# Two-layer transformer block with several attention branches and squared-ReLU feed-forward

A Trainium2 kernel in raw Bass, and a series of changes to it. Each change is traced through the code, then its result is given.

The kernel streams weight units into SBUF, splits each into a high part on ACT and a low part on DVE, and multiplies them on PE into the `acc` banks. Attention runs as a software pipeline over items, one head and one 128-row tile each: PE computes scores, DVE adds the bias and takes the maximum, ACT exponentiates, PE transposes, DVE copies the transpose, PE multiplies by the values, and ACT scales the result out. The L and PT buffers have two slots, the P buffer has three, and `aux` banks 0 to 3 hold the scores, transposes and products. Counting semaphores such as `sc_done`, `l_done`, `p_done`, `pt_done`, `ptc_done`, `pv_done` and `y_done` order the stages, with item numbers running on through the three attention loops. Weight units are placed between items by the `between` callbacks of each engine.

## The inputs

The reference program's inputs, by name, type and shape:

~~~text
x: float32 [1, 256, 1024]
mem: float32 [1, 256, 1024]
w_in: float32 [1, 1024, 3080]
b_fgt: float32 [1, 8]
rel_bias: float32 [1, 8, 257]
g_fox_out: float32 [1, 512]
g_chk_out: float32 [1, 512]
w_out: float32 [1, 1024, 1024]
g_mix_pre: float32 [1, 1024]
g_mix_post: float32 [1, 1024]
g_mem_kv: float32 [1, 1024]
w_mq: float32 [1, 1024, 1024]
w_mk: float32 [1, 1024, 1024]
w_mv: float32 [1, 1024, 1024]
w_mo: float32 [1, 1024, 1024]
g_mem_pre: float32 [1, 1024]
g_mem_post: float32 [1, 1024]
w_ff1: float32 [1, 1024, 4096]
w_ff2: float32 [1, 4096, 1024]
g_ff_pre: float32 [1, 1024]
g_ff_post: float32 [1, 1024]
norm_mix_g_2: float32 [1, 1024]
w_in_2: float32 [1, 1024, 8280]
conv_w_2: float32 [1, 4, 3072]
a_log_2: float32 [1, 8]
dt_bias_2: float32 [1, 8]
gdn_norm_g_2: float32 [1, 128]
q_norm_g_2: float32 [1, 128]
k_norm_g_2: float32 [1, 128]
w_out_2: float32 [1, 1024, 1024]
norm_mlp_g_2: float32 [1, 1024]
w_mlp_up_2: float32 [1, 1024, 4096]
w_mlp_down_2: float32 [1, 4096, 1024]
~~~

## The kernel

This version passes the check below. Parts that the changes do not touch are left out, as marked.

~~~python
from contextlib import ExitStack
import numpy as np
import concourse.bass as bass
from concourse import mybir
F32 = mybir.dt.float32
F32R = mybir.dt.float32r
ALU = mybir.AluOpType
ACT = mybir.ActivationFunctionType
AX_X = mybir.AxisListType.X
P = 128
S = 256
NT = S // P
D = 1024
KC = D // P
EPS = 1e-6
NEG = -1e30
FH, FD = 8, 64
DFOX = FH * FD
CHUNK, MAX_REL = 64, 128
MH, MD = 4, 256
FF = 4096
GH, GD = 8, 128
AH, AKV, AD = 8, 2, 128
IH, ID = 8, 64
TOPK = 64
ROPE_THETA = 500000.0
AR, IR = AD // 8, ID // 8
RAW_SLOTS = 3
SPLIT_SLOTS = 2
AHEAD = SPLIT_SLOTS - 1
C_ID, C_CAUSAL, C_ZERO, C_SEL, C_DMASK = 0, 128, 384, 640, 648
C_LEVEL = C_DMASK + P
LEVELS = 7
C_COS = C_LEVEL + LEVELS * P
C_SIN = C_COS + NT * AR
C_ICOS = C_SIN + NT * AR
C_ISIN = C_ICOS + NT * IR
N_CONST = C_ISIN + NT * IR
O_FQ, O_FK, O_FV, O_F, O_CQ, O_CK, O_CV = 0, 512, 1024, 1536, 1544, 2056, 2568
O_QKV, O_Z, O_GAB, O_AQ, O_AKV, O_IQ, O_IKW, O_GA, O_GB = 0, 3072, 4096, 4112, 5136, 5648, 6160, 6232, 7256
# ... lines 41 to 58 left out
def rel_rows(rel_bias):
    idx = np.clip(P + np.arange(P)[:, None] - np.arange(S)[None, :], -MAX_REL, MAX_REL) + MAX_REL
    return np.ascontiguousarray(np.transpose(rel_bias[0][:, idx], (1, 0, 2)))
V_GAIN, V_NARROW = 0, 8 * KC
V_BC8 = V_NARROW + KC * 96
V_HEAD = V_BC8 + 24
V_CONV = V_HEAD + 3 * P
N_SMALL = V_CONV + 24 * 4
def small_inputs(a):
    def chunks(g):
        return g.reshape(-1, P).T
    def rows(wgt, c0, n):
        return wgt[0][:, c0:c0 + n].reshape(KC, P, n).transpose(1, 0, 2)
    gains = [a["g_mem_kv"], a["g_mix_pre"], np.concatenate([a["g_fox_out"], a["g_chk_out"]], 1), a["g_mem_pre"],
# ... lines 73 to 78 left out
def weight_units(w):
    units, of = [], {}
    def rows(name, c0, n, k0, kc):
        return w[name][0, k0 * P:(k0 + kc) * P, c0:c0 + n].rearrange("(c p) n -> p c n", p=P)
    def group(tag, form, name, c0, ncol, kchunks=KC):
        ids = []
        if form == "B":
# ... lines 86 to 132 left out
    def __init__(self):
        self.seen = {}
    def wait(self, eng, sem, k=1):
        key = (id(eng), id(sem))
        self.seen[key] = self.seen.get(key, 0) + k
        eng.wait_ge(sem, self.seen[key])
def build_program(nc, w, consts, small, rel, out):
    units, of = weight_units(w)
    NU = len(units)
    ctx = ExitStack()
    with ctx:
        def sb(name, shape, dt=F32, at=ctx):
            return at.enter_context(nc.sbuf_tensor("s_" + name, shape, dt))
        def sem(name):
            return ctx.enter_context(nc.semaphore(name))
        w_raw = [sb(f"w_raw{i}", [P, 2048]) for i in range(RAW_SLOTS)]
        w_hi = [sb(f"w_hi{i}", [P, 2048], F32R) for i in range(SPLIT_SLOTS)]
        w_lo = [sb(f"w_lo{i}", [P, 2048], F32R) for i in range(SPLIT_SLOTS)]
        h_hi = sb("h_hi", [P, KC, S], F32R)
        h_lo = sb("h_lo", [P, KC, S], F32R)
        x = sb("x", [P, NT, D])
        xn = sb("xn", [P, NT, D])
        cst = sb("cst", [P, N_CONST])
        sm = sb("sm", [P, N_SMALL])
        gcol = sm[:, V_GAIN:V_NARROW].rearrange("p (j c) -> p j c", c=KC)
        ws_raw = sm[:, V_NARROW:V_BC8].rearrange("p (c n) -> p c n", c=KC)
        bc8 = sm[:, V_BC8:V_HEAD].rearrange("p (j h) -> p j h", h=8)
        ghead = sm[:, V_HEAD:V_CONV].rearrange("p (j d) -> p j d", d=P)
        gpost = sb("gpost", [P, D])
        ws_hi = sb("ws_hi", [P, KC, 96], F32R)
        ws_lo = sb("ws_lo", [P, KC, 96], F32R)
        stat = sb("stat", [P, 64])
        rstd = sb("rstd", [P, 64])
        nmax = sb("nmax", [P, 56])
        rsum = sb("rsum", [P, 56])
        rinv = sb("rinv", [P, 56])
        half = sb("half", [P, 32])
        junk = sb("junk", [P, 512])
        sel_l = sb("sel_l", [104, 8, S])
        sel_a = sb("sel_a", [104, S])
        sel_r = sb("sel_r", [104, S])
        cum = sb("cum", [8, S])
        gate8 = sb("gate8", [P, 8, 16])
        def softmax_buffers(at, tag):
            return (sb("L" + tag, [P, 2, S], at=at), sb("P" + tag, [P, 3, S], at=at), sb("PT" + tag, [P, 2, NT, P], at=at))
        conv_h = sb("conv_h", [P, 24, 4])
        hsum = sb("hsum", [P, 80])
        hrms = sb("hrms", [P, 80])
        gq4 = sb("gq4", [P, P])
        r1 = ExitStack()
        bufs1 = softmax_buffers(r1, "1")
        mqT = sb("mqT", [P, KC, S], at=r1)
        fqT, fkT = mqT[:, 0:4, :], mqT[:, 4:8, :]
        fv = sb("fv", [P, NT, 512], at=r1)
        cqT = sb("cqT", [P, 4, S], at=r1)
        ckT = sb("ckT", [P, 4, S], at=r1)
        cv = sb("cv", [P, NT, 512], at=r1)
        relb = sb("relb", [P, FH, S], at=r1)
        y = sb("y", [P, NT, D], at=r1)
        mem = y
        mkT = sb("mkT", [P, KC, S], at=r1)
        mv = sb("mv", [P, NT, D], at=r1)
        m_hi = sb("m_hi", [P, KC, S], F32R, at=r1)
        m_lo = sb("m_lo", [P, KC, S], F32R, at=r1)
        r1.close()
        r2 = ExitStack()
        hid_hi = sb("hid_hi", [P, FF // P, S], F32R, at=r2)
        hid_lo = sb("hid_lo", [P, FF // P, S], F32R, at=r2)
        hid_r = sb("hid_r", [P, 2, 512], at=r2)
        hid_v = sb("hid_v", [P, 2, 512], at=r2)
        r2.close()
        a0 = ExitStack()
        qkvT = sb("qkvT", [P, 24, S], at=a0)
        b0 = ExitStack()
        bufs2 = softmax_buffers(b0, "2")
        aqT = sb("aqT", [P, AH, S], at=b0)
        akT = sb("akT", [P, AKV, S], at=b0)
        av = sb("av", [P, NT, AKV * AD], at=b0)
        selb = sb("selb", [P, NT, S], at=b0)
        score = sb("score", [P, NT, S], at=b0)
        work = junk[:, 0:S]
        top8 = sb("top8", [P, 8], at=b0)
        relu_i = sb("relu_i", [P, 2, S], at=b0)
        aqk = sb("aqk", [P, NT, AH + AKV, AD], at=b0)
        iqk = sb("iqk", [P, NT, IH + 2, ID], at=b0)
        iw = sb("iw", [P, NT, IH], at=b0)
        iqkT = sb("iqkT", [P, IH // 2 + 1, S], at=b0)
        rope_t = sb("rope_t", [P, 4, (AH + AKV) * AR], at=b0)
        cin = sb("cin", [P, 2, 2, 3 + S], at=b0)
        conv_t = sb("conv_t", [P, S], at=b0)
        tanh_c = sb("tanh_c", [P, 2, 512], at=b0)
        b0.close()
        b1 = ExitStack()
        khat = sb("khat", [P, NT, GH, GD], at=b1)
        kb = sb("kb", [P, NT, GH, GD], at=b1)
        qh = sb("qh", [P, NT, GH, GD], at=b1)
        vb = sb("vb", [P, NT, GH, GD], at=b1)
        kbg = sb("kbg", [P, GH, GD], at=b1)
        kdec = sb("kdec", [P, GH, GD], at=b1)
# ... lines 232 to 236 left out
        APT = sb("APT", [P, NT, GH, 2, P], at=b2)
        DT = sb("DT", [P, NT, GH, P], at=b2)
# ... lines 239 to 255 left out
        acc = [ctx.enter_context(nc.psum_tensor(f"acc{i}", [P, 512], F32)) for i in range(4)]
        aux = [ctx.enter_context(nc.psum_tensor(f"aux{i}", [P, 512], F32)) for i in range(4)]
# ... lines 258 to 262 left out
        ss_done, rstd_done, xn_done, nt_tr, nt_hi, nt_lo = [sem(n) for n in (
            "ss_done", "rstd_done", "xn_done", "nt_tr", "nt_hi", "nt_lo")]
        ws_hi_done, ws_lo_done, ws_mm = sem("ws_hi_done"), sem("ws_lo_done"), sem("ws_mm")
        set_done, rel_done = sem("set_done"), sem("rel_done")
        gate_v, gate_a, gate_tr, gate_ct, sel_done = [sem(n) for n in ("gate_v", "gate_a", "gate_tr", "gate_ct", "sel_done")]
        ev = sem("ev")
        sc_done, l_done, p_done, pt_done, ptc_done, pv_done, rinv_done, y_done = [sem(n) for n in (
            "sc_done", "l_done", "p_done", "pt_done", "ptc_done", "pv_done", "rinv_done", "y_done")]
        post_tmp, x_done, relu_done, hid_hi_done, hid_lo_done = [sem(n) for n in (
            "post_tmp", "x_done", "relu_done", "hid_hi_done", "hid_lo_done")]
# ... lines 273 to 285 left out
        r_mm, r_copied, qs_mm, qs_done, o_mm, o_done, o_ss, o_rms, merged_done = [sem("out_" + n) for n in (
            "r_mm", "r_copied", "qs_mm", "qs_done", "o_mm", "o_done", "o_ss", "o_rms", "merged")]
        def ident():
            return cst[:, C_ID:C_ID + P]
        N = Count()
        NTS = ["mem", "mix", "y", "mpre", "memo", "ff"]
        GAIN = {"mem": 0, "mix": 1, "y": 2, "mpre": 3, "memo": None, "ff": 4, "mix2": 5, "merged": None, "mlp2": 6}
        XN = {"mem": y, "memo": y}
        SOURCE = {"mem": y, "y": y, "memo": y}
        def unit_hi(act, u):
            act.wait_ge(w_loaded[u % RAW_SLOTS], 16 * (u // RAW_SLOTS + 1))
            if u >= SPLIT_SLOTS:
                act.wait_ge(unit_done, u - SPLIT_SLOTS + 1)
            act.activation(w_hi[u % SPLIT_SLOTS][:], w_raw[u % RAW_SLOTS][:], ACT.Copy).then_inc(w_hi_done, 1)
        def unit_lo(dve, u):
            dve.wait_ge(w_hi_done, u + 1)
            dve.tensor_tensor(w_lo[u % SPLIT_SLOTS][:], w_raw[u % RAW_SLOTS][:], w_hi[u % SPLIT_SLOTS][:].bitcast(F32),
                              ALU.subtract).then_inc(w_lo_done, 1)
        def narrow_mm(pe, k, t, bank, c0, n):
            ts, cs, o = slice(t * P, (t + 1) * P), slice(c0, c0 + n), bank[:, t * n:(t + 1) * n]
            pe.matmul(o, h_hi[:, k, ts], ws_hi[:, k, cs], start=k == 0 and t == 0, stop=False, skip_group_check=True)
            pe.matmul(o, h_hi[:, k, ts], ws_lo[:, k, cs], start=False, stop=False, skip_group_check=True)
            return pe.matmul(o, h_lo[:, k, ts], ws_hi[:, k, cs], start=False, stop=k == KC - 1, skip_group_check=True)
        def unit_mm(pe, u, hi, lo, narrow=()):
            q = units[u]
            pe.wait_ge(w_lo_done, u + 1)
            if q["before"] is not None:
                for b, n in zip(q["banks"], q["before"]):
                    if n:
                        pe.wait_ge(acc_free[b], n)
            wh, wl = w_hi[u % SPLIT_SLOTS], w_lo[u % SPLIT_SLOTS]
            if q["form"] == "A":
                for kk in range(4):
                    k = q["k0"] + kk
                    cs = slice(kk * 512, (kk + 1) * 512)
                    for t in range(NT):
                        ts = slice(t * P, (t + 1) * P)
                        o = acc[q["banks"][t]][:]
                        pe.matmul(o, hi[:, k, ts], wh[:, cs], start=q["first"] and kk == 0, stop=False)
                        pe.matmul(o, hi[:, k, ts], wl[:, cs], start=False, stop=False)
                        for bank, c0, n in narrow:
                            i = narrow_mm(pe, k, t, bank, c0, n)
                            if k == KC - 1 and t == NT - 1:
                                i.then_inc(ws_mm, 1)
                        i = pe.matmul(o, lo[:, k, ts], wh[:, cs], start=False, stop=q["last"] and kk == 3)
            else:
                for m in range(2):
                    o = acc[q["banks"][0]][:, m * S:(m + 1) * S]
                    for k in range(KC):
                        cs = slice(k * 256 + m * P, k * 256 + (m + 1) * P)
                        pe.matmul(o, wh[:, cs], hi[:, k, :], start=k == 0, stop=False)
                        pe.matmul(o, wh[:, cs], lo[:, k, :], start=False, stop=False)
                        i = pe.matmul(o, wl[:, cs], hi[:, k, :], start=False, stop=k == KC - 1)
            i.then_inc(unit_done, 1)
        def released(u):
            q, v = units[u], u
            while units[v]["before"] is None:
                v -= 1
            return [(b, n + 1) for b, n in zip(q["banks"], units[v]["before"])]
        def wait_copied(pe, tag):
            for u in of[tag]:
                for b, n in released(u):
                    pe.wait_ge(acc_free[b], n)
        def small_mm(pe, bank, c0, n):
            for t in range(NT):
                for k in range(KC):
                    ts, cs, o = slice(t * P, (t + 1) * P), slice(c0, c0 + n), bank[:, t * n:(t + 1) * n]
                    pe.matmul(o, h_hi[:, k, ts], ws_hi[:, k, cs], start=k == 0, stop=False)
                    pe.matmul(o, h_hi[:, k, ts], ws_lo[:, k, cs], start=False, stop=False)
                    i = pe.matmul(o, h_lo[:, k, ts], ws_hi[:, k, cs], start=False, stop=k == KC - 1)
            i.then_inc(ws_mm, 1)
        def nt_act_stats(act, n, src, groups):
            for j, (c0, c1) in enumerate(groups):
                for t in range(NT):
                    for c in range(c0, c1, 512):
                        act.activation(junk[:], src[:, t, c:c + 512], ACT.Square,
                                       accum_out=stat[:, col(n, j, t, (c - c0) // 512)]).then_inc(ss_done, 1)
                        N.wait(act, ss_done)
        def col(n, j, t, half_no):
            c = 4 * NCOL[n] + (2 * half_no + t if len(GROUPS[n]) == 1 else 2 * j + t)
            return slice(c, c + 1)
        NCOL = {"mem": 0, "mix": 1, "y": 2, "mpre": 3, "ff": 4, "mix2": 5, "mlp2": 6, "p_out": 7, "p_mo": 8, "p_ff2": 9}
        GROUPS = {n: [(0, D)] for n in NCOL}
# ... lines 369 to 381 left out
        def nt_dve_scale(dve, n, src, dst):
            N.wait(dve, rstd_done)
            c = 4 * NCOL[n]
            for j, (c0, c1) in enumerate(GROUPS[n]):
                for t in range(NT):
                    r = rstd[:, c + 2 * j + t:c + 2 * j + t + 1]
                    dve.tensor_scalar(dst[:, t, c0:c1], src[:, t, c0:c1], r, None, ALU.mult).then_inc(xn_done, 1)
        def nt_pe(pe, src, ready):
            for j in range(4):
# ... lines 391 to 397 left out
                i.then_inc(nt_tr, 1)
        def nt_act(act, n, hi):
            for j in range(4):
                N.wait(act, nt_tr)
                for kk in range(2):
                    k = 2 * j + kk
                    g = 1.0 if GAIN[n] is None else gcol[:, GAIN[n], k:k + 1]
                    act.activation(hi[:, k, :], aux[j][:, kk * S:(kk + 1) * S], ACT.Copy, scale=g).then_inc(nt_hi, 1)
        def nt_dve(dve, n, hi, lo):
            for j in range(4):
                for kk in range(2):
                    k = 2 * j + kk
                    if kk == 0:
                        N.wait(dve, nt_hi, 2)
                    g = 1.0 if GAIN[n] is None else gcol[:, GAIN[n], k:k + 1]
                    dve.scalar_tensor_tensor(lo[:, k, :], aux[j][:, kk * S:(kk + 1) * S], g, hi[:, k, :].bitcast(F32),
                                             ALU.mult, ALU.subtract).then_inc(nt_lo, 1)
        def evac_b(act, u, dst, scale=1.0):
            act.wait_ge(unit_done, u + 1)
            act.activation(dst, acc[units[u]["banks"][0]][:], ACT.Copy, scale=scale).then_inc(acc_free[units[u]["banks"][0]], 1)
        def evac_a(act, u, dsts, scale=1.0):
            act.wait_ge(unit_done, u + 1)
            for t in range(NT):
                b = units[u]["banks"][t]
                act.activation(dsts[t], acc[b][:], ACT.Copy, scale=scale).then_inc(acc_free[b], 1)
        def bufs(i):
            return bufs1 if i < I_DSA else bufs2
        def at_pe_scores(pe, i, it):
            if i >= 2:
                pe.wait_ge(l_done, i - 1)
            nk = it["nk"]
            o = aux[i % 2][:, 0:nk]
            for j, (a, b) in enumerate(it["qk"]):
                m = pe.matmul(o, a, b, start=j == 0, stop=j == len(it["qk"]) - 1)
            m.then_inc(sc_done, 1)
        def at_dve_mask(dve, i, it):
            N.wait(dve, sc_done)
            if i >= 2:
                dve.wait_ge(p_done, i - 1)
            nk = it["nk"]
            dve.tensor_tensor_reduce(out=bufs(i)[0][:, i % 2, 0:nk], in0=aux[i % 2][:, 0:nk], in1=it["bias"], scale=-it["scale"],
                                     scalar=3e38, op0=ALU.add, op1=ALU.min, accum_out=nmax[:, i:i + 1]).then_inc(l_done, 1)
        def at_act_exp(act, i, it):
            N.wait(act, l_done)
            if i >= 3:
                act.wait_ge(pt_done, i - 2)
            nk = it["nk"]
            act.activation(bufs(i)[1][:, i % 3, 0:nk], bufs(i)[0][:, i % 2, 0:nk], ACT.Exp, bias=nmax[:, i:i + 1], scale=-1.0,
                           accum_out=rsum[:, i:i + 1]).then_inc(p_done, 1)
        def at_pe_tr(pe, i, it):
            N.wait(pe, p_done)
            if i >= 2:
                pe.wait_ge(y_done, i - 1)
            for b in range(it["nk"] // P):
                m = pe.transpose(aux[2 + i % 2][:, b * P:(b + 1) * P], bufs(i)[1][:, i % 3, b * P:(b + 1) * P], ident())
            m.then_inc(pt_done, 1)
        def at_dve_copy(dve, i, it):
            N.wait(dve, pt_done)
            if i >= 2:
                dve.wait_ge(pv_done, i - 1)
            nb = it["nk"] // P
            dve.tensor_copy(bufs(i)[2][:, i % 2, 0:nb, :], aux[2 + i % 2][:, 0:nb * P]).then_inc(ptc_done, 1)
            dve.wait_ge(p_done, i + 1)
            dve.reciprocal(rinv[:, i:i + 1], rsum[:, i:i + 1]).then_inc(rinv_done, 1)
        def at_pe_pv(pe, i, it):
            N.wait(pe, ptc_done)
            nb = it["nk"] // P
            dv = it["dv"]
            for b in range(nb):
                m = pe.matmul(aux[2 + i % 2][:, S:S + dv], bufs(i)[2][:, i % 2, b, :], it["v"][b], start=b == 0, stop=b == nb - 1)
            m.then_inc(pv_done, 1)
        def at_act_out(act, i, it):
            N.wait(act, pv_done)
            act.wait_ge(rinv_done, i + 1)
            act.activation(it["out"], aux[2 + i % 2][:, S:S + it["dv"]], ACT.Copy, scale=rinv[:, i:i + 1]).then_inc(y_done, 1)
        def fox_items():
            items = []
            for h in range(FH):
                r, m = 64 * (h % 2), h // 2
                for t in range(NT):
                    ts, nk = slice(t * P, (t + 1) * P), (t + 1) * P
                    items.append(dict(nk=nk, scale=1.0, dv=FD,
                                      qk=[(fqT[r:r + 64, m, ts], fkT[r:r + 64, m, 0:nk]), (sel_l[r:r + 40, h, ts], sel_r[r:r + 40, 0:nk])],
                                      bias=cst[:, C_CAUSAL + 2 * P - nk:C_CAUSAL + 2 * P],
                                      v=[fv[:, b, h * FD:(h + 1) * FD] for b in range(t + 1)],
                                      out=y[:, t, h * FD:(h + 1) * FD]))
            for h in range(FH):
                r, m = 64 * (h % 2), h // 2
                for t in range(NT):
                    ts, nk = slice(t * P, (t + 1) * P), (t + 1) * P
                    items.append(dict(nk=nk, scale=1.0, dv=FD,
                                      qk=[(cqT[r:r + 64, m, ts], ckT[r:r + 64, m, 0:nk])],
                                      bias=relb[:, h, S - nk:S],
                                      v=[cv[:, b, h * FD:(h + 1) * FD] for b in range(t + 1)],
                                      out=y[:, t, DFOX + h * FD:DFOX + (h + 1) * FD]))
            return items
        def mem_items():
            items = []
            for h in range(MH):
                for t in range(NT):
# ... lines 498 to 504 left out
        FOX, MEM = fox_items(), mem_items()
        I_MEM = len(FOX)
        I_DSA = I_MEM + len(MEM)
# ... lines 508 to 518 left out
        DSA = dsa_items()
# ... lines 520 to 543 left out
        def wait_read(eng, u):
            for b, n in released(u):
                eng.wait_ge(acc_free[b], n)
        HB = {"ff1": 0, "up": 16}
        def hid_act_relu(act, tag, j):
            u = of[tag][j]
            act.wait_ge(unit_done, u + 1)
            if j >= 2:
                wait_read(act, u - 2)
            act.activation(hid_r[:, j % 2, :], acc[units[u]["banks"][0]][:], ACT.Relu).then_inc(relu_done, 1)
        def hid_dve_sq(dve, tag, j):
            u = of[tag][j]
            N.wait(dve, relu_done)
            if j >= 2:
                dve.wait_ge(hid_lo_done, HB[tag] + j - 1)
            b = units[u]["banks"][0]
            dve.scalar_tensor_tensor(hid_v[:, j % 2, :], acc[b][:], 0.0, hid_r[:, j % 2, :], ALU.max, ALU.mult).then_inc(acc_free[b], 1)
        def hid_act_hi(act, tag, j):
            wait_read(act, of[tag][j])
            act.activation(hid_hi[:, 2 * j:2 * j + 2, :], hid_v[:, j % 2, :], ACT.Copy).then_inc(hid_hi_done, 1)
        def hid_dve_lo(dve, tag, j):
            N.wait(dve, hid_hi_done)
            dve.tensor_tensor(hid_lo[:, 2 * j:2 * j + 2, :], hid_v[:, j % 2, :], hid_hi[:, 2 * j:2 * j + 2, :].bitcast(F32),
                              ALU.subtract).then_inc(hid_lo_done, 1)
        def advance_hi(act, u):
            if u + AHEAD < NU:
                unit_hi(act, u + AHEAD)
        def advance_lo(dve, u):
            if u + AHEAD < NU:
                unit_lo(dve, u + AHEAD)
        EVAC_B = {"fq": (fqT, 0.125), "fk": (fkT, 1.0), "cq": (cqT, 0.125), "ck": (ckT, 1.0), "mk": (mkT, 1.0), "mq": (mqT, 0.0625)}
        EVAC_A = {"fv": fv, "cv": cv}
        def act_unit(act, tag, j):
            u = of[tag][j]
            advance_hi(act, u)
            if tag in EVAC_B:
                dst, scale = EVAC_B[tag]
                evac_b(act, u, dst[:, 2 * j:2 * j + 2, :], scale)
            elif tag in EVAC_A and units[u]["last"]:
                evac_a(act, u, [EVAC_A[tag][:, t, :] for t in range(NT)])
            elif tag == "mv" and units[u]["last"]:
                g = j // 2
                evac_a(act, u, [mv[:, t, g * 512:(g + 1) * 512] for t in range(NT)])
            elif tag == "iq" and units[u]["last"]:
                evac_a(act, u, [iqk[:, t, 0:IH, :].rearrange("p h d -> p (h d)") for t in range(NT)])
            elif tag == "aq" and units[u]["last"]:
                g = j // 2
                evac_a(act, u, [aqk[:, t, 4 * g:4 * g + 4, :].rearrange("p h d -> p (h d)") for t in range(NT)])
            elif tag == "akv" and units[u]["last"]:
                act.wait_ge(unit_done, u + 1)
                for t in range(NT):
                    b = units[u]["banks"][t]
                    act.activation(aqk[:, t, AH:, :].rearrange("p h d -> p (h d)"), acc[b][:, 0:AKV * AD], ACT.Copy)
                    act.activation(av[:, t, :], acc[b][:, AKV * AD:], ACT.Copy).then_inc(acc_free[b], 1)
        def attention_pe(pe, items, i0, between):
            for i in range(len(items) + 3):
                if i < len(items):
                    at_pe_scores(pe, i0 + i, items[i])
                if 2 <= i <= len(items) + 1:
                    at_pe_tr(pe, i0 + i - 2, items[i - 2])
                if i >= 3:
                    at_pe_pv(pe, i0 + i - 3, items[i - 3])
                between(i)
        def attention_act(act, items, i0, between):
            for i in range(len(items) + 3):
                if i < len(items):
                    at_act_exp(act, i0 + i, items[i])
                if i >= 3:
                    at_act_out(act, i0 + i - 3, items[i - 3])
                between(i)
        def attention_dve(dve, items, i0, between):
            for i in range(len(items) + 2):
                if i < len(items):
                    at_dve_mask(dve, i0 + i, items[i])
                if i >= 2:
                    at_dve_copy(dve, i0 + i - 2, items[i - 2])
                between(i)
        MEMU = [("mk", j) for j in range(4)] + [("mv", j) for j in range(4)]
        def mem_unit_at(i):
            return MEMU[i // 4] if i % 4 == 3 and i // 4 < len(MEMU) else None
        def both(ap, n=NT):
            return ap.unsqueeze(1).broadcast_to([ap.shape[0], n] + list(ap.shape[1:]))
        g16 = [gate8[:, j, :].rearrange("p (t h) -> p t h", t=NT) for j in range(8)]
        BETA, EG, A_EXP = g16[7], g16[5], gate8[:, 3, 0:8]
        def gates2_act(act):
            N.wait(act, g2_in)
            act.activation(gate8[:, 2, :], gate8[:, 1, :], ACT.Exp).then_inc(g2_a, 1)
            act.activation(A_EXP, bc8[:, 1, :], ACT.Exp).then_inc(g2_a, 1)
            act.activation(g16[6], aux[0][:, 0:32].rearrange("p (t c) -> p t c", t=NT)[:, :, 8:16], ACT.Tanh, scale=0.5).then_inc(g2_a, 1)
            act.wait_ge(g2_a, 1)
            act.activation(gate8[:, 4, :], gate8[:, 2, :], ACT.Ln, bias=1.0).then_inc(g2_a, 1)
        def gates2_dve_in(dve):
            N.wait(dve, ws_mm)
            dve.tensor_tensor(g16[0], aux[0][:, 0:32].rearrange("p (t c) -> p t c", t=NT)[:, :, 0:8], both(bc8[:, 2, :]), ALU.add)
            dve.drain()
            dve.scalar_tensor_tensor(g16[1], g16[0], -1.0, g16[0], ALU.mult, ALU.min).then_inc(g2_in, 1)
        def gates2_dve(dve):
            dve.wait_ge(g2_a, 4)
            dve.tensor_scalar(BETA, g16[6], 0.5, 0.5, ALU.mult, ALU.add)
            dve.scalar_tensor_tensor(g16[1], g16[0], 0.0, g16[4], ALU.max, ALU.add)
            dve.drain()
            dve.scalar_tensor_tensor(g16[2], g16[1], -1.0, both(A_EXP), ALU.mult, ALU.mult).then_inc(g2_g, 1)
        def gates2_pe(pe):
            pe.wait_ge(g2_g, 1)
            for t in range(NT):
                i = pe.transpose(aux[3][0:8, t * P:(t + 1) * P], gate8[:, 2, t * 8:(t + 1) * 8], ident())
            i.then_inc(g2_tr, 1)
        def gates2_dve_sum(dve):
            dve.wait_ge(g2_tr, 1)
            for t in range(NT):
                ts = slice(t * P, (t + 1) * P)
                dve.tensor_tensor_scan(cum[:, ts], sel_a[0:8, ts], aux[3][0:8, ts], 0.0, ALU.mult, ALU.add)
            dve.drain()
            dve.tensor_copy(sel_r[0:8, :], cum[:]).then_inc(g2_ct, 1)
            dve.tensor_scalar(sel_a[32:40, :], cum[:], -1.0, None, ALU.mult).then_inc(g2_ct, 1)
        def gates2_pool(pool):
            pool.wait_ge(g2_ct, 2)
            pool.tensor_tensor(sel_l[0:40], both(sel_a[0:40, :], 8),
                               cst[0:40, C_SEL:C_SEL + 8].unsqueeze(2).broadcast_to([40, 8, S]), ALU.mult).then_inc(g2_sel, 1)
        def gates2_pe_tm(pe):
            pe.wait_ge(g2_ct, 2)
            for t in range(NT):
                i = pe.transpose(aux[3][:, t * 8:(t + 1) * 8], cum[:, t * P:(t + 1) * P], cst[0:8, C_ID:C_ID + 8])
            i.then_inc(g2_tm, 1)
        def gates2_act_eg(act):
            act.wait_ge(g2_tm, 1)
            act.activation(gate8[:, 5, :], aux[3][:, 0:16], ACT.Exp).then_inc(g2_eg, 1)
        def rope(dve, v, heads, n, c_cos, c_sin, t):
            cos, sin = [cst[:, c + t * n:c + (t + 1) * n].unsqueeze(1).broadcast_to([P, heads, n]) for c in (c_cos, c_sin)]
# ... lines 673 to 681 left out
        def ik_act(act):
            act.wait_ge(ws_mm, 3)
            for t in range(NT):
                c = t * 72
                act.activation(iqk[:, t, IH:IH + 2, :], both(aux[1][:, c:c + ID]), ACT.Copy).then_inc(ik_done, 1)
                act.activation(iw[:, t, :], aux[1][:, c + ID:c + ID + IH], ACT.Copy, scale=float(IH * ID) ** -0.5).then_inc(ik_done, 1)
        def idx_rope_dve(dve):
            wait_copied(dve, "iq")
            dve.wait_ge(ik_done, 2 * NT)
            for t in range(NT):
                if t:
                    dve.wait_ge(rope_i, t)
                rope(dve, iqk[:, t], IH + 2, IR, C_ICOS, C_ISIN, t).then_inc(rope_i, 1)
# ... lines 695 to 705 left out
        def idx_tr_act(act):
            for b in range(3):
                act.wait_ge(iqT_mm, b + 1)
                n = 2 if b < 2 else 1
                act.activation(iqkT[:, 2 * b:2 * b + n, :], aux[b][:, 0:n * S], ACT.Copy).then_inc(iqT_copied, 1)
        def idx_scores(eng, which, t, tick):
            for h in range(IH):
                j, nk = t * IH + h, (t + 1) * P
                r = 64 * (h % 2)
                if which == "pe":
# ... lines 716 to 719 left out
                    pe.matmul(aux[h % 2][:, 0:nk], iqkT[r:r + 64, h // 2, t * P:(t + 1) * P], iqkT[r:r + 64, IH // 2, 0:nk],
                              start=True, stop=True).then_inc(idx_mm, 1)
                elif which == "act":
                    act = eng
                    act.wait_ge(idx_mm, j + 1)
                    if j >= 2:
                        act.wait_ge(idx_acc, j - 1)
                    act.activation(relu_i[:, h % 2, 0:nk], aux[h % 2][:, 0:nk], ACT.Relu).then_inc(idx_relu, 1)
                else:
                    dve = eng
                    dve.wait_ge(idx_relu, j + 1)
                    if h == 0:
                        dve.tensor_scalar(score[:, t, 0:nk], relu_i[:, 0, 0:nk], iw[:, t, 0:1], None, ALU.mult).then_inc(idx_acc, 1)
                    else:
                        dve.wait_ge(idx_acc, j)
# ... lines 735 to 754 left out
        XF = xn[:].rearrange("p t d -> p (t d)")
# ... lines 756 to 775 left out
        def aqk_pool(pool):
            pool.wait_ge(aqk_ss, NT)
            pool.tensor_scalar(hsum[:, 0:20], hsum[:, 0:20], 1.0 / AD, EPS, ALU.mult, ALU.add)
            pool.drain()
            pool.tensor_tensor(hrms[:, 0:20], hsum[:, 0:20], half[:, 0:20], ALU.pow).then_inc(aqk_rms, 1)
# ... lines 781 to 792 left out
        def aqk_act(act):
            for j in range(5):
                act.wait_ge(aT_mm, j + 1)
                dst = aqT[:, 2 * j:2 * j + 2, :] if j < 4 else akT[:, 0:2, :]
                act.activation(dst, aux[j % 4][:], ACT.Copy).then_inc(aT_copied, 1)
# ... lines 798 to 830 left out
        def qkv_act_tanh(act, j):
            act.wait_ge(conv_done, j + 1)
            act.wait_ge(conv2_done, j + 1)
            if j >= 2:
                act.wait_ge(qkv_done, j - 1)
            act.activation(tanh_c[:, j % 2, :], qkvT[:, 2 * j:2 * j + 2, :].rearrange("p m s -> p (m s)"), ACT.Tanh).then_inc(tanh_done, 1)
        def qkv_dve(dve, j):
            dve.wait_ge(tanh_done, j + 1)
            v = qkvT[:, 2 * j:2 * j + 2, :].rearrange("p m s -> p (m s)")
            dve.scalar_tensor_tensor(v, tanh_c[:, j % 2, :], 1.0, v, ALU.add, ALU.mult).then_inc(qkv_done, 1)
        def gate_act(act, tag, j):
# ... lines 842 to 844 left out
            for t in range(NT):
                n = base + t
                if n >= 2:
                    wait_read(act, u - 2)
                act.activation(tanh_g[:, n % 2, :], acc[units[u]["banks"][t]][:], ACT.Tanh, scale=0.5).then_inc(gate_tanh, 1)
        def gate_dve(dve, tag, j):
            u = of[tag][j]
# ... lines 852 to 865 left out
        def gate_norm_dve(dve):
            for t in range(NT):
                v = zg[:, t, :].rearrange("p (h d) -> p h d", d=GD)
                dve.tensor_tensor(v, v, both(gq4[:], GH), ALU.mult)
        TOK = [(kind, n, g) for kind in (1, 0, 2) for n in range(NT) for g in range(2)]
# ... lines 871 to 886 left out
        def tok_dve(dve, b):
            kind, n, g = TOK[b]
            if kind < 2:
                dve.wait_ge(tok_sq, b + 1)
                c = 20 + (0 if kind == 1 else 16) + 8 * n + 4 * g
                dve.tensor_reduce(hsum[:, c:c + 4], sqb[:, b % 2, :].rearrange("p (h d) -> p h d", d=GD), AX_X, ALU.add).then_inc(tok_ss, 1)
# ... lines 893 to 899 left out
        def per_head(ap):
            return ap.unsqueeze(2).broadcast_to([P, GH, GD])
# ... lines 902 to 918 left out
        BACK = [(kind, n, g) for kind in range(3) for n in range(NT) for g in range(2)]
# ... lines 920 to 929 left out
        def back_act(act, b):
            kind, n, g = BACK[b]
            act.wait_ge(back_mm, b + 1)
            dst = khT[:, n, 4 * g:4 * g + 4, :] if kind == 0 else kbqT[:, kind - 1, n, 4 * g:4 * g + 4, :]
            act.activation(dst, aux[b % 4][:].rearrange("p (h s) -> p h s", h=4), ACT.Copy).then_inc(back_copied, 1)
# ... lines 935 to 943 left out
        def dt_dve(dve, b):
            n, g = b // 2, b % 2
            dve.wait_ge(dt_mm, b + 1)
            dve.tensor_tensor(DT[:, n, 4 * g:4 * g + 4, :], aux[b][:].rearrange("p (h s) -> p h s", h=4),
                              both(cst[:, C_DMASK:C_DMASK + P], 4), ALU.add).then_inc(dt_add, 1)
        def dt_act(act, b):
            n, g = b // 2, b % 2
            act.wait_ge(dt_add, b + 1)
            v = DT[:, n, 4 * g:4 * g + 4, :]
            act.activation(v, v, ACT.Exp).then_inc(dt_done, 1)
        def kdec_dve(dve):
            dve.wait_ge(dt_done, 2)
            dve.tensor_tensor(kdec[:], khat[:, 0], DT[:, 0, :, P - 1:P].broadcast_to([P, GH, GD]), ALU.mult).then_inc(kdec_done, 1)
            dve.wait_ge(kdec_done, 1)
# ... lines 958 to 974 left out
        def level(l):
            return both(cst[:, C_LEVEL + l * P:C_LEVEL + (l + 1) * P], 4)
# ... lines 977 to 1041 left out
        wTn = kbqT[:, 1, 0]
        def heads(pe, bank, g, f):
            for hh in range(4):
                parts = f(4 * g + hh, hh)
                for j, (a, b) in enumerate(parts):
                    i = pe.matmul(bank[:, hh * P:(hh + 1) * P], a, b, start=j == 0, stop=j == len(parts) - 1)
            return i
# ... lines 1049 to 1072 left out
        def res_act(act, n):
            dst = [(vnew, 1.0), (vb[:, 0], 1.0), (S1, 1.0)] if n == 0 else [(wTn, -1.0), (vnew, 1.0)]
            base = 6 * n
            for k, (d, s) in enumerate(dst):
                for g in range(2):
                    act.wait_ge(r_mm, base + 2 * k + g + 1)
                    bank = aux[g] if n or k != 1 else aux[2 + g]
                    act.activation(d[:, 4 * g:4 * g + 4, :], bank[:].rearrange("p (h d) -> p h d", h=4), ACT.Copy, scale=s).then_inc(r_copied, 1)
        def res_dve(dve):
            for g in range(2):
# ... lines 1083 to 1108 left out
        def merge_pool(pool):
            pool.wait_ge(o_ss, NT)
            pool.tensor_scalar(hsum[:, 52:68], hsum[:, 52:68], 1.0 / GD, EPS, ALU.mult, ALU.add)
            pool.drain()
            pool.tensor_tensor(hrms[:, 52:68], hsum[:, 52:68], half[:, 0:16], ALU.pow).then_inc(o_rms, 1)
        def plain_add(dve, tag):
            for g in range(2):
                u = of[tag][(g + 1) * len(of[tag]) // 2 - 1]
                dve.wait_ge(unit_done, u + 1)
                for t in range(NT):
                    b, cs = units[u]["banks"][t], slice(g * 512, (g + 1) * 512)
                    dve.tensor_tensor(x[:, t, cs], x[:, t, cs], acc[b][:], ALU.add).then_inc(acc_free[b], 1)
            dve.drain()
            for t in range(NT):
                dve.engine_nop().then_inc(x_done, 1)
        GATES = [("z", j) for j in range(4)] + [("ga", j) for j in range(4)] + [("gb", j) for j in range(4)]
        def gate_pair(q):
            return GATES[q - 1] if q >= 2 and q % 2 == 0 else None
        DSA_UNITS = {1: 6, 4: 7, 7: 8, 10: 9, 13: 10, 15: 11}
# ... lines 1128 to 1175 left out
        def _(act):
# ... lines 1177 to 1184 left out
            act.wait_ge(small_in, 16)
            act.activation(ws_hi[:], ws_raw, ACT.Copy).then_inc(ws_hi_done, 1)
            nt_act(act, "mem", m_hi)
            nt_act(act, "mix", h_hi)
            for j in range(2):
                act_unit(act, "fq", j)
            N.wait(act, gate_v)
            act.activation(gate8[:, 2, :], gate8[:, 1, :], ACT.Exp).then_inc(gate_a, 1)
            N.wait(act, gate_a)
            act.activation(gate8[:, 3, :], gate8[:, 2, :], ACT.Ln, bias=1.0).then_inc(gate_a, 1)
            for tag in ("fk", "fv", "cq", "ck", "cv"):
                for j in range(2):
                    act_unit(act, tag, j)
            def between(i):
                if mem_unit_at(i):
                    act_unit(act, *mem_unit_at(i))
            attention_act(act, FOX, 0, between)
            act.wait_ge(y_done, len(FOX))
            nt_act_stats(act, "y", y, GROUPS["y"])
            nt_act(act, "y", h_hi)
# ... lines 1205 to 1246 left out
            def qkv_tick(j):
                advance_hi(act, of["qkv"][j])
                qkv_act_in(act, j)
                if j >= 2:
                    qkv_act_tanh(act, j - 2)
# ... lines 1252 to 1254 left out
            def between(i):
                if i in DSA_UNITS:
                    qkv_tick(DSA_UNITS[i])
# ... lines 1258 to 1261 left out
            def gate_tick(q):
                advance_hi(act, of[GATES[q][0]][GATES[q][1]])
                if gate_pair(q):
                    gate_act(act, *gate_pair(q))
# ... lines 1266 to 1298 left out
        def _(dve):
# ... lines 1300 to 1306 left out
            N.wait(dve, ws_hi_done)
            dve.tensor_tensor(ws_lo[:], ws_raw, ws_hi[:].bitcast(F32), ALU.subtract).then_inc(ws_lo_done, 1)
            nt_dve(dve, "mem", m_hi, m_lo)
            nt_dve_scale(dve, "mix", x, xn)
            dve.wait_ge(rel_in, 16)
            dve.memset(relb[0:CHUNK, :, 3 * CHUNK:4 * CHUNK], NEG).then_inc(rel_done, 1)
            nt_dve(dve, "mix", h_hi, h_lo)
            N.wait(dve, ws_mm)
            v8 = [gate8[:, j, :].rearrange("p (t h) -> p t h", t=NT) for j in range(5)]
            dve.wait_ge(small_in, 16)
# ... lines 1317 to 1335 left out
            def between(i):
                if mem_unit_at(i):
                    advance_lo(dve, of[mem_unit_at(i)[0]][mem_unit_at(i)[1]])
# ... lines 1339 to 1384 left out
            def qkv_tick(j):
                advance_lo(dve, of["qkv"][j])
                if j >= 1:
                    conv_dve(dve, j - 1)
                if j >= 3:
                    qkv_dve(dve, j - 3)
            def tick():
                qkv_tick(ticks[0])
                ticks[0] += 1
# ... lines 1394 to 1396 left out
            def between(i):
                if i in DSA_UNITS:
                    qkv_tick(DSA_UNITS[i])
# ... lines 1400 to 1404 left out
            def gate_tick(q):
                advance_lo(dve, of[GATES[q][0]][GATES[q][1]])
                if gate_pair(q):
                    gate_dve(dve, *gate_pair(q))
# ... lines 1409 to 1413 left out
            def tick():
                gate_tick(ticks[0])
                ticks[0] += 1
# ... lines 1417 to 1448 left out
        def _(pe):
            nt_count = [0]
            def nt(src, ready):
                nt_pe(pe, src, ready)
                nt_count[0] += 1
            def h_ready():
                pe.wait_ge(nt_lo, 8 * nt_count[0])
# ... lines 1456 to 1473 left out
            def between(i):
                if mem_unit_at(i):
                    tag, j = mem_unit_at(i)
                    unit_mm(pe, of[tag][j], m_hi, m_lo)
            wait_copied(pe, "cv")
            attention_pe(pe, FOX, 0, between)
            pe.wait_ge(y_done, len(FOX))
            nt(xn, lambda e: e.wait_ge(xn_done, 8))
            h_ready()
# ... lines 1483 to 1489 left out
            attention_pe(pe, MEM, I_MEM, lambda i: None)
            nt(y, lambda e: e.wait_ge(y_done, len(FOX) + len(MEM)))
            h_ready()
            for u in of["mo"]:
# ... lines 1494 to 1501 left out
            def mm(tag, *js):
                for j in js or range(len(of[tag])):
                    unit_mm(pe, of[tag][j], h_hi, h_lo)
# ... lines 1505 to 1522 left out
            def between(i):
                if i in DSA_UNITS:
                    mm("qkv", DSA_UNITS[i])
            attention_pe(pe, DSA, I_DSA, between)
            pe.wait_ge(qkv_done, 12)
            pe.wait_ge(y_done, I_DSA + len(DSA))
            for b in range(12):
                tok_pe(pe, b)
# ... lines 1531 to 1559 left out
_STREAMED = ["x", "mem", "w_in", "w_mk", "w_mv", "w_out", "w_mq", "w_mo", "w_ff1", "w_ff2", "g_mix_post", "g_mem_post",
             "g_ff_post", "w_in_2", "w_out_2", "w_mlp_up_2", "w_mlp_down_2"]
def kernel(**inputs):
# ... lines 1563 to 1570 left out
    aps = {name: nc.dram_tensor(name, v.shape, mybir.dt.from_np(v.dtype), kind="ExternalInput").ap()
           for name, v in arrays.items()}
    out = nc.dram_tensor("out_dram", (S, D), F32, kind="ExternalOutput").ap()
# ... lines 1574 to 1578 left out
~~~

## The check

Each version is built for the chip and then run in the instruction-level simulator with its race detector on. The run must end, and the outputs must be finite and agree with the reference within bounds. A version can fail by a data race (a PSUM bank conflict among them), a semaphore race, a deadlock, NaN or inf, wrong values, a read of memory that it has not written, or a refusal by the build. The simulator fills memory that was never written with NaN and refuses most reads of bytes that still belong to an earlier tile.

## Change 1, to the kernel above

~~~diff
--- before.py
+++ after.py
@@ -449,7 +449,7 @@
             if i >= 2:
                 pe.wait_ge(y_done, i - 1)
             for b in range(it["nk"] // P):
-                m = pe.transpose(aux[2 + i % 2][:, b * P:(b + 1) * P], bufs(i)[1][:, i % 3, b * P:(b + 1) * P], ident())
+                m = pe.transpose(aux[2 + i % 2][:, b * P:(b + 1) * P], bufs(i)[1][:, i % 2, b * P:(b + 1) * P], ident())
             m.then_inc(pt_done, 1)
         def at_dve_copy(dve, i, it):
             N.wait(dve, pt_done)
~~~

The change makes `at_pe_tr` take its transpose input from slot `i % 2` of the P buffer instead of slot `i % 3`. Two things are to be checked: whether the slot that `at_pe_tr` reads for an item is the one that `at_act_exp` wrote for that item, and whether the `pt_done` wait in `at_act_exp` keeps a slot intact until its transpose has read it.

`at_act_exp` writes `bufs(i)[1][:, i % 3, 0:nk]`, while `at_pe_tr` now reads `bufs(i)[1][:, i % 2, b * P:(b + 1) * P]`. Item 2 is written to slot 2 and read from slot 0. Item 4 is written to slot 1 and read from slot 0. The slots agree only for items whose number modulo 6 is 0 or 1, so the other items transpose foreign weights.

Item 6 is written to slot 0 under `act.wait_ge(pt_done, i - 2)`, which asks for 4. Each `at_pe_tr` adds one, so 4 covers items 0 to 3. The fifth transpose, item 4's, also reads slot 0. It needs `y_done` at 3, from the output of item 2 in ACT step 5, ahead of item 6's exponential. The scores and mask of item 6 do not wait for it either. Nothing orders that read before the write, so the two race.

The wrong slots of items 2 to 5 would show only in the outputs compared after the run, so the race is met first.

Verdict: it fails with a data race.

Result: the version failed with a data race.

~~~text
RaceCondition: Single-core race (core 0)
WRITE(s_P1) without proper synchronization with prior op READ(s_P1) which is PE instruction #635, but this WRITE is only synchronized with PE instructions through #634.
Prior Instruction I-4484 :  PE Matmult wait:S[y_done]>=3 out=[dt.float32@aux2_set:[[512, 128], [1, 128]]] in=[dt.float32@s_cst_set:[[1768, 128], [1, 128]], dt.float32@s_P1_set:[[768, 128], [1, 128]]] start_tensor_calc=True stop_tensor_calc=True is_transpose=True tile_size=(128, 128) tile_position=(0, 0)  update:S[pt_done]++1
Current Instruction I-795 : ACT Activation wait:S[pt_done]>=4 out=[dt.float32@s_P1_set:[[768, 128], [1, 128]], dt.float32@s_rsum_set+6:[[56, 128], [1, 1]]] in=[dt.float32@s_L1_set:[[512, 128], [1, 128]], dt.float32@s_nmax_set+6:[[56, 128], [1, 1]], -1, 0] func=ActivationFunctionType.Exp  update:S[p_done]++1
~~~

## Change 2, to the kernel above

~~~diff
--- before.py
+++ after.py
@@ -612,11 +612,11 @@
                     at_act_out(act, i0 + i - 3, items[i - 3])
                 between(i)
         def attention_dve(dve, items, i0, between):
-            for i in range(len(items) + 2):
+            for i in range(len(items) + 1):
                 if i < len(items):
                     at_dve_mask(dve, i0 + i, items[i])
-                if i >= 2:
-                    at_dve_copy(dve, i0 + i - 2, items[i - 2])
+                if i >= 1:
+                    at_dve_copy(dve, i0 + i - 1, items[i - 1])
                 between(i)
         MEMU = [("mk", j) for j in range(4)] + [("mv", j) for j in range(4)]
         def mem_unit_at(i):
~~~

The change makes `attention_dve` call `at_dve_copy` one item behind `at_dve_mask` instead of two, and shortens its loop by one step. Two things are to be checked: whether `attention_pe` can reach the `pt_done` and `pv_done` increments that each copy awaits without needing a later DVE instruction, and whether the work in `between` still meets its waits on every engine in the new order.

In step `k` DVE now issues mask `k`, then copy `k - 1`. That copy awaits transpose `k - 1`, which PE issues in step `k + 1` behind scores `k + 1`. Those scores need `l_done` at `k`, given by mask `k - 1`. The transpose needs `y_done` at `k - 2`, from output `k - 3`, which ACT issues after exponential `k`. That exponential needs mask `k`, already ahead of the copy, and the output needs PV `k - 3` from PE step `k`. The copy's `pv_done` at `k - 2` is that same PV. No later DVE instruction is needed.

DVE's `between(k)` now follows a transpose of PE step `k + 1`, so it trails PE by one step. `advance_lo` there splits the next unit. Memory units stand four steps apart and the closest pair in `DSA_UNITS` is 13 and 15, so the split precedes its use. The `w_hi_done` it awaits comes from `advance_hi` in ACT's `between(k)`, which on PE's side asks only for units already multiplied. In DSA tick `j`, `qkv_dve(dve, j - 3)` awaits a tanh of ACT tick `j - 1`, and `qkv_act_tanh(act, j - 2)` awaits `qkv_done` at `j - 3`, from DVE tick `j - 1`, which is at least two steps earlier. The 33 steps make all 32 FOX copies and include step 31.

Verdict: it passes the check.

Result: the version passed the check.

## Change 3, to the kernel above

~~~diff
--- before.py
+++ after.py
@@ -439,10 +439,10 @@
                                      scalar=3e38, op0=ALU.add, op1=ALU.min, accum_out=nmax[:, i:i + 1]).then_inc(l_done, 1)
         def at_act_exp(act, i, it):
             N.wait(act, l_done)
-            if i >= 3:
-                act.wait_ge(pt_done, i - 2)
+            if i >= 2:
+                act.wait_ge(pt_done, i - 1)
             nk = it["nk"]
-            act.activation(bufs(i)[1][:, i % 3, 0:nk], bufs(i)[0][:, i % 2, 0:nk], ACT.Exp, bias=nmax[:, i:i + 1], scale=-1.0,
+            act.activation(bufs(i)[1][:, i % 2, 0:nk], bufs(i)[0][:, i % 2, 0:nk], ACT.Exp, bias=nmax[:, i:i + 1], scale=-1.0,
                            accum_out=rsum[:, i:i + 1]).then_inc(p_done, 1)
         def at_pe_tr(pe, i, it):
             N.wait(pe, p_done)
~~~

The change makes `at_act_exp` write slot `i % 2` of the P buffer instead of `i % 3`, and wait for `pt_done` one item later, starting with the third item. Two things are to be checked: whether the new `pt_done` wait can be met by `attention_pe` without a circular wait, and whether `at_pe_tr` reads for each item the slot that `at_act_exp` wrote for it.

In step `k` PE issues scores `k`, then transpose `k - 2`. Exponential `k` now waits for `pt_done` at `k - 1`, which is that transpose. The transpose needs exponential `k - 2` and, through `y_done` at `k - 3`, output `k - 4`; both stand on ACT ahead of exponential `k`. Scores `k` need only mask `k - 2`. No circular wait arises.

`at_act_exp` writes `bufs(i)[1][:, i % 2, 0:nk]`, so it fills slots 0 and 1 of a buffer declared `[P, 3, S]`. `at_pe_tr` reads `bufs(i)[1][:, i % 3, b * P:(b + 1) * P]`. Items 0 and 1 agree. Item 2, with `t` 0 and `nk` 128, is written to slot 0, but its transpose reads slot 2 into `aux[2]`. The exponentials never fill that slot, so the simulator's NaN filling goes through the transpose into the bank.

Item 3 would also read a wrong slot, 0 where its weights went to 1, but its transpose stands behind item 2's on PE. A chip would transpose stale bytes for item 2, which is wrong there too.

Verdict: it produces NaN or inf.

Result: the version produced NaN or inf.

~~~text
NonfiniteError: aux2 has 16384 nan elements, 100%
~~~
